# A change to a kernel

A Trainium2 kernel in Tile. Each change is traced through the code before it is run; then its result is given, and at the end why.

## The inputs

From the reference program:

~~~python
D_MODEL = 1024
BATCH = 1
SEQ = 512
DEPTH = 2
CHUNK = 64
Q_BLOCK = 128
N_MEM = 256
N_A_LAYERS = DEPTH // 2
N_B_LAYERS = DEPTH - N_A_LAYERS
EPS = 1e-6
M_HEADS = 4
M_HEAD_DIM = D_MODEL // M_HEADS
M_WIDTH = M_HEADS * M_HEAD_DIM
CONV_W = 4
B_HEADS = 8
QK_NOPE = 128
QK_ROPE = 64
QK_HEAD = QK_NOPE + QK_ROPE
V_HEAD = 128
B_WIDTH = B_HEADS * V_HEAD
Q_LORA = 384
KV_LORA = 256
ROPE_THETA = 10000.0
MEM_HEADS = 4
MEM_HEAD_DIM = 128
MEM_WIDTH = MEM_HEADS * MEM_HEAD_DIM
A_IN = 2 * M_WIDTH + 3 * M_WIDTH + 2 * M_HEADS + 2 * MEM_WIDTH
B_IN = Q_LORA + B_WIDTH + 2 * MEM_WIDTH
A_MIX = M_WIDTH + MEM_WIDTH
B_MIX = B_WIDTH + MEM_WIDTH
kernel_name = "yoco_mlstm_mla_memory_trunk"
~~~

The reference program's inputs, by name, type and shape:

~~~text
x: float32 [1, 512, 1024]
mem: float32 [1, 256, 1024]
positions: int32 [1, 512]
a_norm: float32 [1, 1024]
a_w_in: float32 [1, 1024, 6152]
a_conv_w: float32 [1, 4, 2048]
a_conv_b: float32 [1, 2048]
a_ig_bias: float32 [1, 4]
a_fg_bias: float32 [1, 4]
a_h_norm: float32 [1, 1024]
a_w_out: float32 [1, 1536, 1024]
b_norm: float32 [1, 1024]
b_w_in: float32 [1, 1024, 2432]
b_q_lat_norm: float32 [1, 384]
b_w_q_up: float32 [1, 384, 1536]
b_q_gain: float32 [1, 192]
b_w_out: float32 [1, 1536, 1024]
kv_norm: float32 [1024]
w_kv_a: float32 [1024, 320]
kv_lat_norm: float32 [256]
w_kv_b: float32 [256, 2048]
k_gain: float32 [192]
mem_norm: float32 [1024]
mem_w_kv: float32 [2, 1024, 1024]
mem_q_gain: float32 [2, 128]
mem_k_gain: float32 [2, 128]
~~~

## The kernel

This version passes the check below.

~~~python
from contextlib import ExitStack
import concourse.bass as bass
import concourse.tile as tile
from concourse import mybir
from concourse._compat import with_exitstack
from concourse.masks import make_identity
F32 = mybir.dt.float32
F32R = mybir.dt.float32r
I32 = mybir.dt.int32
BF16 = mybir.dt.bfloat16
AF = mybir.ActivationFunctionType
ALU = mybir.AluOpType
AX = mybir.AxisListType
P = 128
S = 512
NT = 4
D = 1024
KT = 8
NM = 256
EPS = 1e-6
_PV = {}
_n = 0
for _name, _w in (("an", 8), ("bn", 8), ("kvn", 8), ("mn", 8), ("cw", 64), ("cb", 16), ("hn", 8),
                  ("qlg", 3), ("kvlg", 2), ("mqg", 2), ("mkg", 2), ("qgn", 1), ("kgn", 1), ("gb", 1),
                  ("qgr", 64), ("kgr", 64), ("inv", 32)):
    _PV[_name] = _n
    _n += _w
NPV = _n
NS2 = 6
ROUND = 1.5 * 2.0 ** 23
TURN = (5.112087819725275e-08, 3.2437010161333668e-12, -2.4743378162384033e-05, -1.0299422801979132e-09)
TWO_PI = (6.283203125, -1.7881393432617188e-05, 6.357301909411278e-08)
PI = 3.1415925
def weave(main, side, plan=()):
    for i, _ in enumerate(main):
        for _ in range(plan[i] if i < len(plan) else 1):
            next(side, None)
    for _ in side:
        pass
def chain(*gens):
    for g in gens:
        yield from g
def drain(g):
    for _ in g:
        pass
@with_exitstack
def trunk(ctx: ExitStack, tc: tile.TileContext, pv_d, pos_d, x_d, memT_d, wmem_d, wg_d, wa_d, woa_d,
          wkva_d, wql_d, wb_d, wkvb_d, wqup_d, wob_d, out_d):
    nc = tc.nc
    V, A, G, PE = nc.vector, nc.scalar, nc.gpsimd, nc.tensor
    cp = ctx.enter_context(tc.tile_pool(name="cp", bufs=1))
    wp = ctx.enter_context(tc.tile_pool(name="wp", bufs=1))
    sp = ctx.enter_context(tc.tile_pool(name="sp", bufs=1))
    dp = ctx.enter_context(tc.tile_pool(name="dp", bufs=1, space=bass.MemoryType.DRAM))
    pp = ctx.enter_context(tc.tile_pool(name="pp", bufs=1, space=bass.MemoryType.PSUM))
    cnt = [0]
    def nm(s):
        cnt[0] += 1
        return f"{s}_{cnt[0]}"
    def st(shape, tag, bufs=1, dt=F32):
        return sp.tile(shape, dt, tag=tag, bufs=bufs, name=nm(tag))
    def tiny(shape, dt=F32):
        return sp.tile(shape, dt, tag="tiny", bufs=40, name=nm("tiny"))
    def s2(shape=(P, 512)):
        return st(list(shape), "s2", NS2)
    def acc(shape=(P, 512)):
        return pp.tile(list(shape), F32, tag="acc", bufs=4, name=nm("acc"))
    def att(shape=(P, 512)):
        return pp.tile(list(shape), F32, tag="att", bufs=2, name=nm("att"))
    def tps(shape=(P, 512)):
        return pp.tile(list(shape), F32, tag="tp", bufs=2, name=nm("tp"))
    pv = cp.tile([P, NPV], F32, name="pv")
    pos = cp.tile([P, NT], I32, name="pos")
    ident = cp.tile([P, P], F32, name="ident")
    mhalf = cp.tile([P, 16], F32, name="mhalf")
    one = cp.tile([P, 1], F32, name="one")
    make_identity(nc, ident)
    G.memset(mhalf, -0.5)
    G.memset(one, 1.0)
    warm = cp.tile([P, 1], F32, name="warm")
    A.activation(warm, one, AF.Exp)
    wps = tps([P, P])
    for _ in range(20):
        PE.transpose(wps, ident, ident)
    def col(name, i=0):
        o = _PV[name] + i
        return pv[:, o:o + 1]
    def split(hi, lo, src, scale=None, eng=V):
        if scale is None:
            A.activation(hi, src, AF.Copy)
            eng.tensor_tensor(out=lo, in0=src, in1=hi.bitcast(F32), op=ALU.subtract)
        else:
            A.activation(hi, src, AF.Identity, scale=scale)
            V.scalar_tensor_tensor(out=lo, in0=src, scalar=scale, in1=hi.bitcast(F32),
                                   op0=ALU.mult, op1=ALU.subtract)
    on_pool = iter(())
    def load(src, nk, ncol, gain=None, pieces=1, raw=None):
        n = nk * ncol
        if raw is None:
            raw = wp.tile([P, 1024], F32, tag="wr", bufs=2, name=nm("wr"))
            nc.sync.dma_start(raw[:, :n], src)
        hi = wp.tile([P, 1024], F32R, tag="wh", bufs=2, name=nm("wh"))
        lo = wp.tile([P, 1024], F32R, tag="wl", bufs=2, name=nm("wl"))
        r3 = raw[:, :n].rearrange("p (k c) -> p k c", k=nk)
        if gain is not None:
            G.tensor_tensor(out=r3, in0=r3, in1=gain.unsqueeze(2).broadcast_to([P, nk, ncol]), op=ALU.mult)
        for i in range(pieces):
            ps_ = slice(i * n // pieces, (i + 1) * n // pieces)
            split(hi[:, ps_], lo[:, ps_], raw[:, ps_], eng=G if next(on_pool, False) else V)
        return (hi[:, :n].rearrange("p (k c) -> p k c", k=nk), lo[:, :n].rearrange("p (k c) -> p k c", k=nk))
    def prod(items, start, stop):
        left = {}
        for it in items:
            left[id(it[0])] = left.get(id(it[0]), 0) + 1
        seen = set()
        for ps, a_, w_, lhs in items:
            for x in a_:
                PE.matmul(ps, x if lhs else w_[0], w_[0] if lhs else x,
                          start=start and id(ps) not in seen, stop=False)
                seen.add(id(ps))
        for ps, a_, w_, lhs in items:
            left[id(ps)] -= 1
            PE.matmul(ps, a_[0] if lhs else w_[1], w_[1] if lhs else a_[0], start=False,
                      stop=stop and left[id(ps)] == 0)
    def prod_tok(pss, act, w, nk, k0, first, last, done=None):
        n = len(pss)
        step = 1 if last else 2
        for t0 in range(0, n, step):
            prod([(pss[t], act(k0 + k, t), w[k] if isinstance(w, list) else sub(w, slice(None), k), True)
                  for t in range(t0, min(n, t0 + step)) for k in range(nk)], first, last)
            if last and done:
                done(t0, pss[t0])
            if step == 2 or t0 % 2 == 1:
                yield
    def sub(pair, *idx):
        return (pair[0][idx], pair[1][idx])
    def rpow(out, ss, mul, add, n):
        t = tiny([P, n])
        G.tensor_scalar(t, ss, mul, add, op0=ALU.mult, op1=ALU.add)
        G.tensor_tensor(out=out, in0=t, in1=mhalf[:, :n], op=ALU.pow)
    def sqsum(src, accum, scale=1.0):
        j = st([P, 512], "junk", 1, BF16)
        A.activation(j[:, :src.shape[-1]], src, AF.Square, scale=scale, accum_out=accum)
    def proj_T(w, hT, ps):
        for k in range(0, KT, 4):
            prod([(ps, sub(hT, slice(None), j), sub(w, slice(None), j), False) for j in range(k, k + 4)],
                 k == 0, k == 4)
            yield
    def rows(hT, k, t):
        return sub(hT, slice(None), k, slice(t * P, (t + 1) * P))
    def silu2(out, src, t=None):
        t = s2() if t is None else t
        A.activation(t, src, AF.Tanh, scale=0.5)
        V.scalar_tensor_tensor(out=out, in0=t, scalar=1.0, in1=src, op0=ALU.add, op1=ALU.mult)
    rs_mem = cp.tile([P, 2], F32, name="rs_mem")
    gg = cp.tile([P, 3], F32, name="gg")
    def load_memT(stats, between=None):
        his, los, sqs = [], [], []
        for q in range(4):
            raw = st([P, 2, NM], "s2", NS2)
            if q % 2 == 0:
                his.append(st([P, 4, NM], "qk", 4, F32R))
                los.append(st([P, 4, NM], "qk", 4, F32R))
            nc.sync.dma_start(raw, memT_d[:, q * 2:q * 2 + 2])
            if between:
                between(q)
            for k in range(2):
                i = (q % 2) * 2 + k
                split(his[-1][:, i], los[-1][:, i], raw[:, k], col("mn", q * 2 + k))
            if stats:
                sq = st([P, 2, NM], "u4", 5)
                G.tensor_tensor(out=sq, in0=raw, in1=raw, op=ALU.mult)
                if sqs:
                    G.tensor_tensor(out=sq, in0=sq, in1=sqs[-1], op=ALU.add)
                sqs.append(sq)
        def tok(k, t):
            i = (slice(None), k % 4, slice(t * P, (t + 1) * P))
            return his[k // 4][i], los[k // 4][i]
        def norm():
            ps = tps([P, 2])
            for t in range(2):
                for k in range(2):
                    PE.matmul(ps[:, t:t + 1], sqs[-1][:, k, t * P:(t + 1) * P], one, start=k == 0, stop=k == 1)
            ss = tiny([P, 2])
            V.tensor_copy(ss, ps)
            rpow(rs_mem, ss, 1.0 / D, EPS, 2)
        return tok, norm
    def mem_kv(l, mT, mkT, mv, preload=None):
        for half in range(2):
            pss = [acc(), acc()]
            for c in range(4):
                i = half * 4 + c
                raw = preload[i] if preload else None
                w = raw if isinstance(raw, tuple) else load(wmem_d[l, i], 2, 512, raw=raw)
                yield from prod_tok(pss, mT, w, 2, 2 * c, c == 0, c == 3)
            if half == 0:
                ss = tiny([P, 2, 4])
                r = tiny([P, 2, 4])
                mks = []
                for t in range(2):
                    mk = s2()
                    mks.append(mk)
                    A.activation(mk, pss[t], AF.Identity, scale=rs_mem[:, t:t + 1])
                    for h in range(4):
                        sqsum(mk[:, h * P:(h + 1) * P], ss[:, t, h:h + 1])
                rpow(r.rearrange("p a b -> p (a b)"), ss.rearrange("p a b -> p (a b)"), 1.0 / P, EPS, 8)
                for t in range(2):
                    for h in range(4):
                        hs = slice(h * P, (h + 1) * P)
                        G.tensor_scalar(mks[t][:, hs], mks[t][:, hs], r[:, t, h:h + 1], None, op0=ALU.mult)
            else:
                for t in range(2):
                    split(mv[0][:, t], mv[1][:, t], pss[t], rs_mem[:, t:t + 1])
                for t in range(2):
                    tp = tps([P, 4, P])
                    for h in range(4):
                        PE.transpose(tp[:, h], mks[t][:, h * P:(h + 1) * P], ident)
                    ts_ = slice(t * P, (t + 1) * P)
                    split(mkT[0][:, :, ts_], mkT[1][:, :, ts_], tp, gg[:, l:l + 1])
    def mem_proj(groups, w_d, hT, gain, tag, mu, extra=None):
        mq = [(st([P, 2, S], *tag[0], F32R), st([P, 2, S], *tag[1], F32R)) for _ in range(2)]
        sz = [st([P, 2, S], *tag[0]) for _ in range(2)]
        rq = st([P, NT, 4], "rq", 1)
        ss = tiny([P, NT, 4])
        mu.extend((mq, sz, rq))
        qs = [s2() for _ in range(NT)]
        h0 = 0
        for ncol, chunks in groups:
            nh = ncol // P
            pss = [acc() for _ in range(NT)]
            def evac(t, ps, h0=h0, nh=nh):
                q = qs[t][:, h0 * P:(h0 + nh) * P]
                A.activation(q, ps[:, :nh * P], AF.Copy)
                for h in range(nh):
                    sqsum(q[:, h * P:(h + 1) * P], ss[:, t, h0 + h:h0 + h + 1])
                if ps.shape[-1] > nh * P:
                    extra(t, ps[:, nh * P:])
            for src, k0, nk in chunks:
                w = load(src, nk, ncol, None if gain is None else pv[:, _PV[gain] + k0:_PV[gain] + k0 + nk])
                yield from prod_tok([ps[:, :ncol] for ps in pss], lambda k, t: rows(hT, k, t), w, nk, k0,
                                    k0 == 0, k0 + nk == KT, evac)
            h0 += nh
        rpow(rq.rearrange("p a b -> p (a b)"), ss.rearrange("p a b -> p (a b)"), 1.0, P * EPS, 16)
        for c in range(4):
            w = load(w_d[c], KT, P, None if gain is None else pv[:, _PV[gain]:_PV[gain] + KT])
            ps = acc()
            yield from proj_T(w, hT, ps)
            silu2(sz[c // 2][:, c % 2], ps)
            tp = tps([P, 4, P])
            for h in range(4):
                PE.transpose(tp[:, h], qs[c][:, h * P:(h + 1) * P], ident)
            for j in range(2):
                split(mq[j][0][:, :, c * P:(c + 1) * P], mq[j][1][:, :, c * P:(c + 1) * P], tp[:, 2 * j:2 * j + 2])
            yield
    def softmax_rows(rows_, rq):
        n = len(rows_)
        mx = tiny([P, n])
        for j, ps in enumerate(rows_):
            V.tensor_reduce(mx[:, j:j + 1], ps, axis=AX.X, op=ALU.max)
        nb = tiny([P, n])
        V.scalar_tensor_tensor(out=nb, in0=mx, scalar=-1.0, in1=rq, op0=ALU.mult, op1=ALU.mult)
        pr = s2([P, 512])
        out = []
        sm = tiny([P, n])
        o = 0
        for j, ps in enumerate(rows_):
            out.append(pr[:, o:o + ps.shape[-1]])
            o += ps.shape[-1]
            A.activation(out[j], ps, AF.Exp, bias=nb[:, j:j + 1], scale=rq[:, j:j + 1], accum_out=sm[:, j:j + 1])
        V.reciprocal(sm, sm)
        for j in range(n):
            V.tensor_scalar(out[j], out[j], sm[:, j:j + 1], None, op0=ALU.mult)
        return out
    def gate_out(yT, row, ps, sz):
        y = s2()
        V.scalar_tensor_tensor(out=y, in0=ps, scalar=0.5, in1=sz, op0=ALU.mult, op1=ALU.mult)
        split(yT[0][:, row], yT[1][:, row], y)
    def mem_attn(mu, mkT, mv, yT):
        mq, sz, rq = mu
        prs, pTs = {}, {}
        def scores(h):
            prs[h] = []
            for j in range(2):
                ps = att([P, 2, 256])
                for t in range(2):
                    tt = 2 * j + t
                    prod([(ps[:, t], sub(mq[h // 2], slice(None), h % 2, slice(tt * P, (tt + 1) * P)),
                           sub(mkT, slice(None), h), True)], True, True)
                prs[h] += softmax_rows([ps[:, 0], ps[:, 1]], rq[:, 2 * j:2 * j + 2, h])
        def trans(h):
            pT = st([P, 2, S], "s4", 2, F32R), st([P, 2, S], ("gt", "z4")[h % 2], 1, F32R)
            for kt in range(2):
                tp = tps()
                for t in range(NT):
                    PE.transpose(tp[:, t * P:(t + 1) * P], prs[h][t][:, kt * P:(kt + 1) * P], ident)
                split(pT[0][:, kt], pT[1][:, kt], tp)
            pTs[h] = pT
        def values(h):
            ps = att()
            prod([(ps, sub(pTs[h], slice(None), kt), sub(mv, slice(None), kt, slice(h * P, (h + 1) * P)), False)
                  for kt in range(2)], True, True)
            gate_out(yT, 8 + h, ps, sz[h // 2][:, h % 2])
        for i in range(6):
            if 0 <= i - 1 < 4:
                trans(i - 1)
            if i < 4:
                scores(i)
            if 0 <= i - 2 < 4:
                values(i - 2)
            yield
    def load_x(src, eng, space=None, between=None):
        xs = []
        for half in range(2):
            ts = []
            for j in range(2):
                if between:
                    between(half * 2 + j)
                t_ = st([P, 2, 512], "u4", 5) if space is None else space[:, half * 2 + j]
                eng.dma_start(t_, src[j * 256:(j + 1) * 256, half * 512:(half + 1) * 512]
                              .rearrange("(t p) c -> p t c", p=P))
                ts += [t_[:, 0], t_[:, 1]]
            xs.append(ts)
        return xs
    def out_proj(w_d, yT, done):
        for half in range(2):
            pss = [acc() for _ in range(NT)]
            for c in range(6):
                w = load(w_d[half * 6 + c], 2, 512)
                yield from prod_tok(pss, lambda k, t: rows(yT, (8, 9, 10, 11, 0, 1, 2, 3, 4, 5, 6, 7)[k], t), w, 2, 2 * c,
                                    c == 0, c == 5, lambda t, ps: done(half, t, ps))
    A.dma_start(pv, pv_d)
    A.dma_start(pos, pos_d)
    tabs = cp.tile([P, 4, NT, 64], F32, name="tabs")
    def rope_tables():
        posf = tiny([P, NT])
        V.tensor_copy(posf, pos)
        ang = s2([P, NT, 32])
        for t in range(NT):
            V.tensor_scalar(ang[:, t], pv[:, _PV["inv"]:_PV["inv"] + 32], posf[:, t:t + 1], None, op0=ALU.mult)
        a = ang.rearrange("p a b -> p (a b)")
        wk = st([P, 6, P], "s4", 2)
        a0, r, t1, t2, g, a1 = (wk[:, i] for i in range(6))
        def rnd(out, src, mag=1.0):
            V.tensor_scalar(out, src, ROUND * mag, ROUND * mag, op0=ALU.add, op1=ALU.subtract)
        def tt(out, x, y, op):
            V.tensor_tensor(out=out, in0=x, in1=y, op=op)
        def fma(out, x, c, y):
            V.scalar_tensor_tensor(out=out, in0=x, scalar=c, in1=y, op0=ALU.mult, op1=ALU.add)
        rnd(a0, a, 2.0 ** 23)
        tt(t1, a, a0, ALU.subtract)
        rnd(a1, t1, 2.0 ** 14)
        tt(r, t1, a1, ALU.subtract)
        V.tensor_scalar(t1, a0, TURN[0], None, op0=ALU.mult)
        rnd(t2, t1)
        tt(g, t1, t2, ALU.subtract)
        fma(g, a0, TURN[1], g)
        V.tensor_scalar(t1, a1, TURN[2], None, op0=ALU.mult)
        rnd(t2, t1)
        tt(t1, t1, t2, ALU.subtract)
        tt(g, g, t1, ALU.add)
        fma(g, a1, TURN[3], g)
        rnd(t2, g)
        tt(g, g, t2, ALU.subtract)
        def reduce():
            V.tensor_scalar(t1, r, 0.15915494309189535, None, op0=ALU.mult)
            rnd(t1, t1)
            for c in TWO_PI:
                fma(r, t1, -c, r)
        reduce()
        fma(r, g, 6.283185307179586, r)
        reduce()
        V.tensor_scalar(r, r, PI, -PI, op0=ALU.min, op1=ALU.max)
        A.activation(a0, r, AF.Abs)
        V.tensor_scalar(a0, a0, -1.0, 1.5707963267948966, op0=ALU.mult, op1=ALU.add)
        A.activation(wk[:, 2:4], wk[:, 0:2], AF.Sin)
        cs = t1.rearrange("p (a b) -> p a b", a=NT)
        sn = t2.rearrange("p (a b) -> p a b", a=NT)
        for i, gname in enumerate(("qgr", "kgr")):
            o = _PV[gname]
            g1 = pv[:, o:o + 32].unsqueeze(1).broadcast_to([P, NT, 32])
            g2 = pv[:, o + 32:o + 64].unsqueeze(1).broadcast_to([P, NT, 32])
            tt(tabs[:, 2 * i, :, 0:32], cs, g1, ALU.mult)
            tt(tabs[:, 2 * i, :, 32:64], cs, g2, ALU.mult)
            V.tensor_scalar(a1, t2, -1.0, None, op0=ALU.mult)
            tt(tabs[:, 2 * i + 1, :, 0:32], a1.rearrange("p (a b) -> p a b", a=NT), g2, ALU.mult)
            tt(tabs[:, 2 * i + 1, :, 32:64], sn, g1, ALU.mult)
    def new_mkv():
        return ((st([P, 4, NM], "mkT", 1, F32R), st([P, 4, NM], "v", 2, F32R)),
                (st([P, 2, 512], "mv", 1, F32R), st([P, 2, 512], "v", 2, F32R)))
    V.tensor_tensor(out=gg[:, 0:2], in0=pv[:, _PV["mqg"]:_PV["mqg"] + 2],
                    in1=pv[:, _PV["mkg"]:_PV["mkg"] + 2], op=ALU.mult)
    V.tensor_tensor(out=gg[:, 2:3], in0=col("qgn"), in1=col("kgn"), op=ALU.mult)
    wraw = st([P, 6, 1024], "yTh"), st([P, 6, 1024], "yTl")
    pre = [wraw[0][:, i] for i in range(6)] + [wraw[1][:, i] for i in range(2)]
    def early(q):
        if q != 2:
            nc.sync.dma_start(pre[min(q, 2)], wmem_d[0, min(q, 2)])
        if q < 2:
            pre[q] = load(None, 2, 512, pieces=2, raw=pre[q])
    mT, mnorm = load_memT(True, early)
    mkT, mv = new_mkv()
    hT = (st([P, KT, S], "hTh", 1, F32R), st([P, KT, S], "hTl", 1, F32R))
    yT = (st([P, 12, S], "yTh", 1, F32R), st([P, 12, S], "yTl", 1, F32R))
    def x_prep(xs, hT):
        rs = tiny([P, NT])
        sa = tiny([P, 2, NT])
        for half in range(2):
            for t in range(NT):
                if t % 2:
                    j = st([P, 512], "m4", 1, BF16)
                    V.scalar_tensor_tensor(out=j, in0=xs[half][t], scalar=1.0, in1=xs[half][t], op0=ALU.mult,
                                           op1=ALU.mult, accum_out=sa[:, half, t:t + 1])
                else:
                    sqsum(xs[half][t], sa[:, half, t:t + 1])
        V.tensor_tensor(out=sa[:, 0], in0=sa[:, 0], in1=sa[:, 1], op=ALU.add)
        rpow(rs, sa[:, 0], 1.0 / D, EPS, NT)
        for half in range(2):
            for t in range(NT):
                if half and t % 2:
                    A.activation(xs[half][t], xs[half][t], AF.Copy, scale=rs[:, t:t + 1])
                else:
                    V.tensor_scalar(xs[half][t], xs[half][t], rs[:, t:t + 1], None, op0=ALU.mult)
        yield
        for k in range(KT):
            tp = tps()
            for t in range(NT):
                PE.transpose(tp[:, t * P:(t + 1) * P], xs[k // 4][t][:, (k % 4) * P:(k % 4 + 1) * P], ident)
            split(hT[0][:, k], hT[1][:, k], tp, col("an", k))
            if k % 2:
                yield
    def rest(j):
        if j < 3:
            nc.sync.dma_start(pre[3 + j], wmem_d[0, 3 + j])
    xs = load_x(x_d, nc.sync, wraw[1][:, 2:6].rearrange("p a (b c) -> p a b c", b=2), rest)
    for i in range(6, 8):
        nc.sync.dma_start(pre[i], wmem_d[0, i])
    kv0 = mem_kv(0, mT, mkT, mv, pre)
    xp = x_prep(xs, hT)
    for _ in range(3):
        next(kv0)
    mnorm()
    next(xp)
    weave(kv0, xp)
    bcol = cp.tile([P, NT, 4, 4], F32, name="bcol")
    em = cp.tile([P, NT, 4], F32, name="em")
    m4 = st([P, S], "m4")
    gtk = st([P, NT, 36], "s4", 2)
    G.memset(gtk, 0.0)
    def gate_cols(t, ps):
        V.tensor_copy(gtk[:, t, 0:4], ps[:, 0:4])
        V.tensor_copy(gtk[:, t, 32:36], ps[:, 4:8])
    def gates():
        ps = tps([36, S])
        for t in range(NT):
            PE.transpose(ps[:, t * P:(t + 1) * P], gtk[:, t], ident)
        gw = st([36, 2, S], "s4", 2)
        fr = gw[32:36, 0]
        e = gw[32:36, 1]
        A.activation(fr, ps[32:36], AF.Identity, bias=pv[32:36, _PV["gb"]:_PV["gb"] + 1])
        A.activation(e, fr, AF.Abs)
        A.activation(e, e, AF.Exp, scale=-1.0)
        A.activation(e, e, AF.Ln, bias=one[32:36])
        lf = s2([4, S])
        V.scalar_tensor_tensor(out=lf, in0=fr, scalar=0.0, in1=e, op0=ALU.min, op1=ALU.subtract)
        ir = s2([4, S])
        A.activation(ir, ps[0:4], AF.Identity, bias=pv[0:4, _PV["gb"]:_PV["gb"] + 1])
        mask = s2([4, S])
        V.memset(mask, 1.0)
        V.memset(mask.rearrange("p (a b) -> p a b", a=NT)[:, :, 0:1], 0.0)
        b = s2([4, S])
        V.tensor_tensor_scan(b, mask, lf, 0.0, op0=ALU.mult, op1=ALU.add)
        R = s2([P, S])
        V.memset(R, 0.0)
        V.tensor_tensor(out=R[0:4], in0=ir, in1=b, op=ALU.subtract)
        b3 = b.rearrange("p (a b) -> p a b", a=NT)
        T = tiny([4, 3, 4])
        V.tensor_copy(T[:, 0], b3[:, :, P - 1])
        V.tensor_tensor(out=T[:, 1, 0:3], in0=T[:, 0, 0:3], in1=T[:, 0, 1:4], op=ALU.add)
        V.tensor_tensor(out=T[:, 2, 0:2], in0=T[:, 1, 0:2], in1=T[:, 0, 2:4], op=ALU.add)
        V.memset(mask, 0.0)
        V.tensor_copy(mask.rearrange("p (a b) -> p a b", a=NT)[:, 1:4, 0], T[:, 0, 0:3])
        V.tensor_tensor_scan(ir, mask, R[0:4], 0.0, op0=ALU.add, op1=ALU.max)
        R3 = R.rearrange("p (a b) -> p a b", a=NT)
        for k in range(1, 4):
            n = NT - k
            V.tensor_tensor(out=R3[32 * k:32 * k + 4, 0:n], in0=R3[0:4, 0:n],
                            in1=T[:, k - 1, 0:n].unsqueeze(2).broadcast_to([4, n, P]), op=ALU.add)
        for h in range(4):
            G.dma_start(m4[32 * h:32 * h + 1, :], ir[h:h + 1, :])
        V.scalar_tensor_tensor(out=lf, in0=b, scalar=-1.0, in1=ir, op0=ALU.mult, op1=ALU.subtract)
        V.tensor_scalar(lf, lf, 85.0, None, op0=ALU.min)
        tp = tps([P, NT, P])
        for c in range(NT):
            PE.transpose(tp[:, c], R[:, c * P:(c + 1) * P], ident)
        for k in range(4):
            V.tensor_copy(bcol[:, :, k], tp[:, :, 32 * k:32 * k + 4])
        tp = tps([P, NT, 4])
        for c in range(NT):
            PE.transpose(tp[:, c], lf[:, c * P:(c + 1) * P], ident[0:4, 0:4])
        A.activation(em, tp, AF.Exp)
    heads = [{} for _ in range(4)]
    def a_qk(h):
        i0 = 4 + 20 * (h // 2) + 12 * (h % 2)
        r = 4 + 2 * (h % 2)
        for n, name in enumerate("qk"):
            heads[h][name] = st([P, 2, S], "qk", 4, F32R), yT[n][:, r:r + 2]
        for i in range(4):
            w = load(wa_d[i0 + i], KT, P)
            ps = acc()
            yield from proj_T(w, hT, ps)
            j = (8 if i >= 2 else 0) + 2 * h + i % 2
            tmp = st([P, 2, S], "kl")
            raw, u = tmp[:, 0], tmp[:, 1]
            A.activation(raw, ps, AF.Copy)
            V.tensor_scalar(u, raw, col("cw", 48 + j), col("cb", j), op0=ALU.mult, op1=ALU.add)
            for d in range(1, 4):
                V.scalar_tensor_tensor(out=u[:, d:], in0=raw[:, :S - d], scalar=col("cw", (3 - d) * 16 + j),
                                       in1=u[:, d:], op0=ALU.mult, op1=ALU.add)
            silu2(u, u, raw)
            hi, lo = heads[h]["qk"[i // 2]]
            split(hi[:, i % 2], lo[:, i % 2], u)
            yield
    def tok_proj(i0, evac):
        pss = [acc() for _ in range(NT)]
        for c in range(4):
            w = load(wa_d[i0 + c], 2, 512)
            yield from prod_tok(pss, lambda k, t: rows(hT, k, t), w, 2, 2 * c, c == 0, c == 3, evac)
    def a_v(pr):
        vs = []
        for j in range(2):
            v = st([P, NT, 258], "v", 2, F32R), st([P, NT, 256], "u4", 5, F32R)
            G.memset(v[0][:, :, 256:258].bitcast(F32), 1.0)
            heads[2 * pr + j]["v"] = v
            vs.append(v)
        def evac(t, ps):
            for j in range(2):
                split(vs[j][0][:, t, 0:256], vs[j][1][:, t], ps[:, j * 256:(j + 1) * 256])
        yield from tok_proj(8 + 20 * pr, evac)
    def a_oz(h):
        gt = st([P, NT, 256], ("gt", "z4")[h % 2])
        heads[h]["g"] = gt
        def evac(t, ps):
            th = s2()
            A.activation(th, ps, AF.Tanh, scale=0.5)
            V.scalar_tensor_tensor(out=th[:, 256:], in0=th[:, 256:], scalar=1.0, in1=ps[:, 256:],
                                   op0=ALU.add, op1=ALU.mult)
            V.scalar_tensor_tensor(out=gt[:, t], in0=th[:, :256], scalar=1.0, in1=th[:, 256:],
                                   op0=ALU.add, op1=ALU.mult)
        yield from tok_proj(4 + 20 * (h // 2) + (8, 16)[h % 2], evac)
    OFF = (0, 512, 896, 1152)
    def blk(c, i):
        o = OFF[c] + (i - c) * P
        return slice(o, o + P)
    def a_attn(h):
        q, k, v, gt = (heads[h][n] for n in "qkvg")
        mb = s2()
        G.partition_broadcast(mb, m4[32 * h:32 * h + 1, :])
        ph = st([P, 1280], "e", 1, F32R)
        pl = st([P, 896], "u4", 5, F32R), st([P, 384], "u4", 5, F32R)
        def low(c, i):
            o = blk(c, i).start - (0 if c < 2 else 896)
            return pl[c // 2][:, o:o + P]
        for c in range(NT):
            n = (NT - c) * P
            e = s2()
            G.tensor_scalar(e[:, :P], mb[:, c * P:(c + 1) * P], -1.0, bcol[:, c, 0, h:h + 1], op0=ALU.mult, op1=ALU.add)
            G.affine_select(e[:, :P], e[:, :P], pattern=[[1, P]], compare_op=ALU.is_ge, fill=-1.0e5, base=0,
                            channel_multiplier=-1)
            A.activation(e[:, :P], e[:, :P], AF.Exp)
            for i in range(c + 1, NT):
                A.activation(e[:, (i - c) * P:(i - c + 1) * P], mb[:, i * P:(i + 1) * P], AF.Exp,
                             bias=bcol[:, c, i - c, h:h + 1], scale=-1.0)
            ps = att()
            m = max(n, 256)
            pm = ps[:, :m]
            prod([(pm, sub(k, slice(None), d, slice(c * P, (c + 1) * P)), sub(q, slice(None), d, slice(S - m, S)), True)
                  for d in range(2)], True, True)
            V.scalar_tensor_tensor(out=e[:, :n], in0=ps[:, m - n:m], scalar=1.0 / 64.0, in1=e[:, :n], op0=ALU.mult,
                                   op1=ALU.mult)
            o = OFF[c] - (0 if c < 2 else 896)
            split(ph[:, OFF[c]:OFF[c] + n], pl[c // 2][:, o:o + n], e[:, :n])
            if c == 1:
                yield
        yield
        num = st([P, NT, 258], "s4", 2)
        ss = tiny([P, NT])
        for i in range(NT):
            ps = att()
            for c in range(i + 1):
                PE.matmul(ps[:, :258], ph[:, blk(c, i)], v[0][:, c], start=c == 0, stop=False)
                PE.matmul(ps[:, :258], low(c, i), v[0][:, c], start=False, stop=False)
                PE.matmul(ps[:, :256], ph[:, blk(c, i)], v[1][:, c], start=False, stop=c == i)
            A.activation(num[:, i], ps[:, :258], AF.Copy)
            sqsum(num[:, i, 0:256], ss[:, i:i + 1])
            if i == 1:
                yield
        den = tiny([P, NT])
        V.scalar_tensor_tensor(out=den, in0=num[:, :, 256], scalar=-1.0, in1=num[:, :, 256], op0=ALU.mult, op1=ALU.max)
        V.tensor_tensor(out=den, in0=den, in1=em[:, :, h], op=ALU.max)
        V.reciprocal(den, den)
        V.tensor_tensor(out=ss, in0=ss, in1=den, op=ALU.mult)
        V.tensor_tensor(out=ss, in0=ss, in1=den, op=ALU.mult)
        r = tiny([P, NT])
        rpow(r, ss, 1.0 / 256, EPS, NT)
        V.scalar_tensor_tensor(out=r, in0=den, scalar=0.25, in1=r, op0=ALU.mult, op1=ALU.mult)
        for i in range(NT):
            V.scalar_tensor_tensor(out=num[:, i, 0:256], in0=num[:, i, 0:256], scalar=r[:, i:i + 1], in1=gt[:, i],
                                   op0=ALU.mult, op1=ALU.mult)
        yield
        yield
        for d in range(2):
            tp = tps()
            for i in range(NT):
                PE.transpose(tp[:, i * P:(i + 1) * P], num[:, i, d * P:(d + 1) * P], ident)
            row = 2 * h + d
            split(yT[0][:, row], yT[1][:, row], tp, col("hn", row))
        yield
    wqa = [(264, [(wg_d[:, k0 * 264:(k0 + nk) * 264], k0, nk) for k0, nk in ((0, 3), (3, 3), (6, 2))]),
           (256, [(wa_d[c], 4 * c, 4) for c in range(2)])]
    wa_d = wa_d[2:]
    mu = []
    on_pool = iter((False,) * 9 + (True,) * 8)
    drain(mem_proj(wqa, wa_d, hT, None, (("u4", 5), ("qk", 4)), mu, gate_cols))
    gates()
    weave(chain(a_qk(0), a_v(0), a_oz(0)), mem_attn(mu, mkT, mv, yT), (1, 0) * 6)
    weave(chain(a_qk(1), a_oz(1)), a_attn(0))
    rope_tables()
    weave(chain(a_qk(2), a_v(1), a_oz(2)), a_attn(1))
    weave(chain(a_qk(3), a_oz(3)), a_attn(2))
    x1 = []
    x1_d = dp.tile([S, D], F32, name="x1_d")
    ss1 = cp.tile([P, NT, 2], F32, name="ss1")
    def a_done(half, t, ps):
        V.tensor_tensor(out=x1[half][t], in0=ps, in1=x1[half][t], op=ALU.add)
        sqsum(x1[half][t], ss1[:, t, half:half + 1])
        nc.sync.dma_start(x1_d[t * P:(t + 1) * P, half * 512:(half + 1) * 512], x1[half][t])
    op = out_proj(woa_d, yT, a_done)
    at = a_attn(3)
    next(at)
    for i in range(12):
        next(op)
        next(at, None)
        if i == 3:
            x1.extend(load_x(x_d, nc.sync))
    drain(at)
    mT, _ = load_memT(False)
    drain(op)
    mkT, mv = new_mkv()
    kv1 = mem_kv(1, mT, mkT, mv)
    hT = (st([P, KT, S], "hTh", 1, F32R), st([P, KT, S], "hTl", 1, F32R))
    yT = (st([P, 12, S], "yTh", 1, F32R), st([P, 12, S], "yTl", 1, F32R))
    def b_prep():
        for t in range(NT):
            s1 = tiny([P, 1])
            V.tensor_tensor(out=s1, in0=ss1[:, t, 0:1], in1=ss1[:, t, 1:2], op=ALU.add)
            rs = tiny([P, 1])
            rpow(rs, s1, 1.0 / D, EPS, 1)
            for half in range(2):
                xn = s2()
                V.tensor_scalar(xn, x1[half][t], rs, None, op0=ALU.mult)
                tp = tps([P, 4, P])
                for k in range(4):
                    PE.transpose(tp[:, k], xn[:, k * P:(k + 1) * P], ident)
                split(hT[0][:, half * 4:half * 4 + 4, t * P:(t + 1) * P],
                      hT[1][:, half * 4:half * 4 + 4, t * P:(t + 1) * P], tp)
            yield
    weave(kv1, b_prep())
    sspe = cp.tile([P, NT], F32, name="sspe")
    ckT, qlT = [], []
    def new_lat(n):
        ts = [st([P, 2, S], "u4", 5, F32R) for _ in range(n)]
        if n == 2:
            return [[t_[:, k] for k in range(2)] for t_ in ts]
        return [[ts[0][:, 0], ts[0][:, 1], ts[1][:, 0]], [ts[2][:, 0], ts[2][:, 1], ts[1][:, 1]]]
    class Latent:
        def __init__(self, w_d, ncol, gain, n, dstT, gname):
            self.w_d, self.ncol, self.gain, self.n, self.dstT, self.gname = w_d, ncol, gain, n, dstT, gname
        def mm(self):
            self.pss = [acc() for _ in range(NT)]
            for c in range(4):
                w = load(self.w_d[c], 2, self.ncol, pv[:, _PV[self.gain] + 2 * c:_PV[self.gain] + 2 * c + 2])
                yield from prod_tok([ps[:, :self.ncol] for ps in self.pss], lambda k, t: rows(hT, k, t), w, 2, 2 * c,
                                    c == 0, c == 3)
        def evac(self):
            ss = tiny([P, NT])
            if self.ncol == 320:
                e = st([P, NT, 320], "e")
                self.cs = [e[:, t] for t in range(NT)]
            else:
                self.cs = [s2() for _ in range(NT)]
            for t in range(NT):
                c_ = self.cs[t]
                A.activation(c_[:, :self.ncol], self.pss[t][:, :self.ncol], AF.Copy)
                sqsum(c_[:, :self.n], ss[:, t:t + 1])
                if self.ncol > self.n:
                    sqsum(c_[:, self.n:self.ncol], sspe[:, t:t + 1])
            r = tiny([P, NT])
            rpow(r, ss, 1.0 / self.n, EPS, NT)
            for t in range(NT):
                c_ = self.cs[t][:, :self.n]
                V.tensor_scalar(c_, c_, r[:, t:t + 1], None, op0=ALU.mult)
        def trans(self):
            self.dstT.extend(new_lat(self.n // P))
            for k in range(self.n // P):
                tp = tps()
                for t in range(NT):
                    PE.transpose(tp[:, t * P:(t + 1) * P], self.cs[t][:, k * P:(k + 1) * P], ident)
                split(self.dstT[0][k], self.dstT[1][k], tp, col(self.gname, k))
    lk = Latent(wkva_d, 320, "kvn", 256, ckT, "kvlg")
    lq = Latent(wql_d, 384, "bn", 384, qlT, "qlg")
    def rope(out, src, ti, tmp, tab):
        G.tensor_tensor(out=out, in0=src, in1=tab(2 * ti, 0, 64), op=ALU.mult)
        G.tensor_tensor(out=tmp[..., 0:32], in0=src[..., 32:64], in1=tab(2 * ti + 1, 0, 32), op=ALU.mult)
        G.tensor_tensor(out=tmp[..., 32:64], in0=src[..., 0:32], in1=tab(2 * ti + 1, 32, 64), op=ALU.mult)
        G.tensor_tensor(out=out, in0=out, in1=tmp, op=ALU.add)
    kb = st([P, NT, 64], "m4")
    kl = st([P, 2, S], "kl", 1, F32R)
    G.memset(kl[64:128, 0].bitcast(F32), 0.0)
    G.memset(kl[0:64, 1].bitcast(F32), 0.0)
    def latents():
        yield from lk.mm()
        lk.evac()
        for t in range(NT):
            rope(kb[:, t], lk.cs[t][:, 256:320], 1, st([P, 64], "qt", 2), lambda i, a, b, t=t: tabs[:, i, t, a:b])
        m = lq.mm()
        for _ in range(6):
            yield next(m)
        lk.trans()
        yield from m
        lq.evac()
        yield
        lq.trans()
    mu = []
    drain(mem_proj([(512, [(wb_d[c], 2 * c, 2) for c in range(4)])], wb_d[4:8], hT, "bn",
                   (("qk", 4), ("u4", 5)), mu))
    weave(latents(), mem_attn(mu, mkT, mv, yT), (1, 0) * 6)
    pairs = {}
    def lat(c, k, t):
        return c[0][k][:, t * P:(t + 1) * P], c[1][k][:, t * P:(t + 1) * P]
    def b_z(p, c):
        d = pairs.setdefault(p, {})
        if c == 0:
            d["z"] = st([P, 2, S], ("z4", "mv")[p % 2])
        sz = d["z"]
        w = load(wb_d[8 + 2 * p + c], KT, P, pv[:, _PV["bn"]:_PV["bn"] + KT])
        ps = acc()
        yield from proj_T(w, hT, ps)
        silu2(sz[:, c], ps)
        yield
    def b_kv(p):
        d = pairs.setdefault(p, {})
        kns = st([P, NT, 256], "s4", 2)
        krs = s2([P, NT, P])
        d["v"] = vt = st([P, NT, 256], ("gt", "mkT")[p % 2])
        d["ks"] = kns, krs
        w = load(wkvb_d[p], 2, 512)
        for t in range(NT):
            ps = acc()
            prod([(ps, lat(ckT, k, t), sub(w, slice(None), k), True) for k in range(2)], True, True)
            V.tensor_copy(kns[:, t], ps[:, 0:256])
            A.activation(vt[:, t], ps[:, 256:512], AF.Copy)
            ss = tiny([P, 2])
            for h in range(2):
                sqsum(kns[:, t, h * P:(h + 1) * P], ss[:, h:h + 1])
            V.tensor_scalar(ss, ss, sspe[:, t:t + 1], None, op0=ALU.add)
            r2 = tiny([P, 2])
            rpow(r2, ss, 1.0 / 192, EPS, 2)
            for h in range(2):
                hs = slice(h * P, (h + 1) * P)
                V.tensor_scalar(kns[:, t, hs], kns[:, t, hs], r2[:, h:h + 1], None, op0=ALU.mult)
                G.tensor_scalar(krs[:, t, h * 64:(h + 1) * 64], kb[:, t], r2[:, h:h + 1], None, op0=ALU.mult)
            yield
    def b_T(p, name, h):
        d = pairs[p]
        main, rp = d["ks" if name == "k" else "qs"]
        tp = tps()
        if h < 2:
            pair = d.setdefault(name + "n", [])
            pair.append(st([P, 2, S], "qk", 4, F32R))
            for t in range(NT):
                PE.transpose(tp[:, t * P:(t + 1) * P], main[:, t, h * P:(h + 1) * P], ident)
            split(pair[h][:, 0], pair[h][:, 1], tp, gg[:, 2:3] if name == "k" else None)
            return
        d[name + "r"] = r = st([P, 2, S], "v", 2, F32R)
        for t in range(NT):
            PE.transpose(tp[:, t * P:(t + 1) * P], rp[:, t], ident)
        for h in range(2):
            hs, other = slice(h * 64, (h + 1) * 64), slice(64 - h * 64, 128 - h * 64)
            A.activation(r[hs, h], tp[hs], AF.Copy)
            if name == "k":
                V.tensor_copy(r[other, h], tp[hs])
            V.tensor_tensor(out=(kl[hs, h] if name == "k" else r[other, h]), in0=tp[hs], in1=r[hs, h].bitcast(F32),
                            op=ALU.subtract)
    def b_q(p):
        d = pairs[p]
        d["rq"] = rqp = st([P, NT, 2], "rqp", 2)
        w = load(wqup_d[p][:, 0:768], 2, 384), load(wqup_d[p][:, 768:1152], 1, 384)
        qns = st([P, NT, 256], "s4", 2)
        qrs = s2([P, NT, P])
        d["qs"] = qns, qrs
        ssq = tiny([P, NT, 2])
        for t in range(NT):
            ps = acc([P, 384])
            prod([(ps, lat(qlT, k, t), sub(w[k // 2], slice(None), k % 2), True) for k in range(3)], True, True)
            p3 = ps.rearrange("p (a b) -> p a b", a=2)
            V.tensor_copy(qns[:, t].rearrange("p (a b) -> p a b", a=2), p3[:, :, 0:P])
            qx = st([P, 2, 64], "qx", 2)
            A.activation(qx, p3[:, :, P:192], AF.Copy)
            for h in range(2):
                sqsum(p3[:, h], ssq[:, t, h:h + 1])
            rope(qrs[:, t].rearrange("p (a b) -> p a b", a=2), qx, 0, st([P, 2, 64], "qt", 2),
                 lambda i, a, b, t=t: tabs[:, i, t, a:b].unsqueeze(1).broadcast_to([P, 2, b - a]))
            yield
        rpow(rqp.rearrange("p a b -> p (a b)"), ssq.rearrange("p a b -> p (a b)"), 1.0, 192 * EPS, 8)
    def b_attn(p):
        kn, qn, kh, qr, vt, sz, rqp = (pairs[p][n] for n in ("kn", "qn", "kr", "qr", "v", "z", "rq"))
        prs, pTs = {}, {}
        def scores(h, tiles):
            ps = acc() if p < 3 and tiles[0] == 2 else att()
            views = []
            for j, i in enumerate(tiles):
                n = (i + 1) * P
                m = max(n, 256)
                qs = slice(i * P, (i + 1) * P)
                pt = ps[:, j * 256:j * 256 + m]
                prod([(pt, (qn[h][:, 0, qs], qn[h][:, 1, qs]), (kn[h][:, 0, :m], kn[h][:, 1, :m]), True)],
                     True, False)
                PE.matmul(pt, qr[:, h, qs], kh[:, h, :m], start=False, stop=False)
                PE.matmul(pt, qr[:, h, qs], kl[:, h, :m], start=False, stop=True)
                V.memset(pt[0:64, n - 64:n], -1.0e30)
                views.append(pt[:, :n])
            prs[h, tiles] = softmax_rows(views, rqp[:, tiles[0]:tiles[-1] + 1, h])
        def trans(h, tiles):
            if tiles[0] == 0:
                pTs[h] = st([P, 1280], "e", 1)
            tp = tps()
            n = 0
            for i, pr in zip(tiles, prs[h, tiles]):
                for c in range(i + 1):
                    PE.transpose(tp[:, n:n + P], pr[:, c * P:(c + 1) * P], ident)
                    n += P
            o = tiles[0] * (tiles[0] + 1) // 2 * P
            if tiles[0] == 2:
                A.activation(pTs[h][:, o:o + n], tp[:, :n], AF.Copy)
            else:
                V.tensor_copy(pTs[h][:, o:o + n], tp[:, :n])
        def values(h):
            ps = att()
            for i in range(NT):
                for c in range(i + 1):
                    o = (i * (i + 1) // 2 + c) * P
                    PE.matmul(ps[:, i * P:(i + 1) * P], vt[:, c, h * P:(h + 1) * P], pTs[h][:, o:o + P],
                              start=c == 0, stop=c == i)
            gate_out(yT, 2 * p + h, ps, sz[:, h])
        units = [(h, tiles) for h in range(2) for tiles in ((0, 1), (2,), (3,))]
        lag = 2
        for n in range(len(units) + lag + 1):
            if n < len(units):
                scores(*units[n])
            if 0 <= n - lag < len(units):
                trans(*units[n - lag])
            m = n - lag - 1
            if m >= 0 and m % 3 == 2:
                values(m // 3)
            yield
    def b_pair(p):
        yield from b_kv(p)
        yield from b_q(p)
        todo = [(n, h) for h in range(3) for n in "kq"]
        for _ in chain(b_z(p, 0), b_z(p, 1)):
            yield
            b_T(p, *todo.pop(0))
    drain(b_pair(0))
    for p in range(1, 4):
        weave(b_pair(p), b_attn(p - 1), (0,) * 5)
    x1 = load_x(x1_d, nc.sync)
    def b_done(half, t, ps):
        o = s2()
        V.tensor_tensor(out=o, in0=ps, in1=x1[half][t], op=ALU.add)
        A.dma_start(out_d[t * P:(t + 1) * P, half * 512:(half + 1) * 512], o)
    with tc.manual_schedule(engines={mybir.EngineType.PE}):
        weave(out_proj(wob_d, yT, b_done), b_attn(3), (0,1,1,1,1,1,1,1,2))
_OUTS = [((1, S, D), 'float32')]
def _pack(i):
    import numpy as np
    def c(a):
        return np.ascontiguousarray(a)
    def cols(v):
        v = np.asarray(v, dtype=np.float32).reshape(-1, P)
        return v.T
    def chunk(w, k0, nk, c0, nc_):
        b = w[k0 * P:(k0 + nk) * P, c0:c0 + nc_].reshape(nk, P, nc_)
        return b.transpose(1, 0, 2).reshape(P, nk * nc_)
    f = {k: np.asarray(v) for k, v in i.items()}
    gb = np.zeros((P, 1), np.float32)
    gb[0:4, 0] = f["a_ig_bias"][0]
    gb[32:36, 0] = f["a_fg_bias"][0]
    inv = (10000.0 ** (-np.arange(0, 64, 2, dtype=np.float64) / 64)).astype(np.float32)
    qg, kg = f["b_q_gain"][0], f["k_gain"]
    def rep(v):
        return np.broadcast_to(v, (P, v.shape[0]))
    pv = np.concatenate([
        cols(f["a_norm"][0]), cols(f["b_norm"][0]), cols(f["kv_norm"]), cols(f["mem_norm"]),
        cols(f["a_conv_w"][0]), cols(f["a_conv_b"][0]), cols(f["a_h_norm"][0]), cols(f["b_q_lat_norm"][0]),
        cols(f["kv_lat_norm"]), cols(f["mem_q_gain"]), cols(f["mem_k_gain"]), cols(qg[:128]), cols(kg[:128]), gb,
        rep(qg[128:]), rep(kg[128:]), rep(inv)], axis=1)
    assert pv.shape == (P, NPV)
    r = {}
    r["pv"] = c(pv)
    r["pos"] = c(f["positions"][0].reshape(NT, P).T)
    r["x"] = c(f["x"][0])
    r["memT"] = c(f["mem"][0].T.reshape(KT, P, NM).transpose(1, 0, 2))
    r["wmem"] = c(np.stack([np.stack([chunk(f["mem_w_kv"][l], 2 * k, 2, half * 512, 512)
                                      for half in range(2) for k in range(4)]) for l in range(2)]))
    wa = f["a_w_in"][0]
    r["wg"] = c(chunk(np.concatenate([wa[:, 5128:5384], wa[:, 5120:5128]], axis=1), 0, KT, 0, 264))
    ch = [chunk(wa, 4 * k, 4, 5384, 256) for k in range(2)]
    ch += [chunk(wa, 0, KT, 5640 + t * P, P) for t in range(4)]
    def qk(h):
        return [chunk(wa, 0, KT, base + h * 256 + t * P, P) for base in (0, 1024) for t in range(2)]
    def oz(h):
        w = np.concatenate([wa[:, 3072 + h * 256:3328 + h * 256], wa[:, 4096 + h * 256:4352 + h * 256]], axis=1)
        return [chunk(w, 2 * k, 2, 0, 512) for k in range(4)]
    for pr in range(2):
        ch += qk(2 * pr)
        ch += [chunk(wa, 2 * k, 2, 2048 + pr * 512, 512) for k in range(4)]
        ch += oz(2 * pr) + qk(2 * pr + 1) + oz(2 * pr + 1)
    r["wa"] = c(np.stack(ch))
    def wout(w):
        return c(np.stack([chunk(w, (8, 10, 0, 2, 4, 6)[cc], 2, half * 512, 512)
                           for half in range(2) for cc in range(6)]))
    r["woa"] = wout(f["a_w_out"][0])
    r["wkva"] = c(np.stack([chunk(f["w_kv_a"], 2 * k, 2, 0, 320) for k in range(4)]))
    wb = f["b_w_in"][0]
    r["wql"] = c(np.stack([chunk(wb, 2 * k, 2, 0, 384) for k in range(4)]))
    ch = [chunk(wb, 2 * k, 2, 384 + 1024, 512) for k in range(4)]
    for t in range(4):
        ch.append(chunk(wb, 0, KT, 384 + 1024 + 512 + t * P, P))
    for t in range(8):
        ch.append(chunk(wb, 0, KT, 384 + t * P, P))
    r["wb"] = c(np.stack(ch))
    kvb = f["w_kv_b"].reshape(256, 4, 2, 2, P).transpose(0, 1, 3, 2, 4).reshape(256, 2048)
    r["wkvb"] = c(np.stack([chunk(kvb, 0, 2, p * 512, 512) for p in range(4)]))
    r["wqup"] = c(np.stack([chunk(f["b_w_q_up"][0], 0, 3, p * 384, 384) for p in range(4)]))
    r["wob"] = wout(f["b_w_out"][0])
    return r
def kernel(**inputs):
    import numpy as _np
    import concourse.bacc as _bacc
    import concourse.tile as _tile
    from concourse import mybir as _mybir
    from concourse.bass_utils import run_bass_kernel_spmd as _run
    nc = _bacc.Bacc("TRN2", target_bir_lowering=False, num_devices=1)
    packed = _pack(inputs)
    arrays, args = {}, []
    for name in ("pv", "pos", "x", "memT", "wmem", "wg", "wa", "woa", "wkva", "wql", "wb", "wkvb", "wqup",
                 "wob"):
        a = packed[name]
        arrays[f"in_{name}_dram"] = a
        args.append(nc.dram_tensor(f"in_{name}_dram", a.shape, _mybir.dt.from_np(a.dtype), kind="ExternalInput").ap())
    args.append(nc.dram_tensor("out_0_dram", (S, D), _mybir.dt.from_np(_np.dtype("float32")),
                               kind="ExternalOutput").ap())
    with _tile.TileContext(nc, schedule_with_timeline_sim=True) as tc:
        trunk(tc, *args)
    r = _run(nc, [arrays], core_ids=[0])
    return r.results[0]["out_0_dram"].reshape(1, S, D)
~~~

## The check

Each version is built for the chip and then run in the instruction-level simulator with its race detector on. The run must end, and the outputs must be finite and agree with the reference within bounds. A version can fail by a data race, a semaphore race, a deadlock, NaN or inf, wrong values, a read of memory that it has not written, or a refusal by the build. The simulator fills memory that was never written with NaN and refuses most reads of bytes that still belong to an earlier tile. Tile gives a tile its slot at its first write; tiles of one tag take their slots in the order in which the code first writes them, while other ready work may be reordered; a deadlock over slots is found when the kernel is built.

## Change 1, to the kernel above

~~~diff
--- before.py
+++ after.py
@@ -788,7 +788,7 @@
             hs, other = slice(h * 64, (h + 1) * 64), slice(64 - h * 64, 128 - h * 64)
             A.activation(r[hs, h], tp[hs], AF.Copy)
             if name == "k":
-                V.tensor_copy(r[other, h], tp[hs])
+                V.tensor_copy(r[other, h], r[hs, h])
             V.tensor_tensor(out=(kl[hs, h] if name == "k" else r[other, h]), in0=tp[hs], in1=r[hs, h].bitcast(F32),
                             op=ALU.subtract)
     def b_q(p):
@@ -827,8 +827,9 @@
                      True, False)
                 PE.matmul(pt, qr[:, h, qs], kh[:, h, :m], start=False, stop=False)
                 PE.matmul(pt, qr[:, h, qs], kl[:, h, :m], start=False, stop=True)
-                V.memset(pt[0:64, n - 64:n], -1.0e30)
                 views.append(pt[:, :n])
+            for v in views:
+                V.memset(v[0:64, -64:], -1.0e30)
             prs[h, tiles] = softmax_rows(views, rqp[:, tiles[0]:tiles[-1] + 1, h])
         def trans(h, tiles):
             if tiles[0] == 0:
@@ -871,15 +872,15 @@
             yield
             b_T(p, *todo.pop(0))
     drain(b_pair(0))
-    for p in range(1, 4):
-        weave(b_pair(p), b_attn(p - 1), (0,) * 5)
+    weave(b_pair(1), b_attn(0), (0,) * 5)
     x1 = load_x(x1_d, nc.sync)
     def b_done(half, t, ps):
         o = s2()
         V.tensor_tensor(out=o, in0=ps, in1=x1[half][t], op=ALU.add)
         A.dma_start(out_d[t * P:(t + 1) * P, half * 512:(half + 1) * 512], o)
     with tc.manual_schedule(engines={mybir.EngineType.PE}):
-        weave(out_proj(wob_d, yT, b_done), b_attn(3), (0,1,1,1,1,1,1,1,2))
+        weave(chain(*(b_pair(p) for p in range(2, 4)), out_proj(wob_d, yT, b_done)),
+              chain(*(b_attn(p) for p in range(1, 4))), ((0,) * 5 + (1,) * 9) * 3)
 _OUTS = [((1, S, D), 'float32')]
 def _pack(i):
     import numpy as np
~~~

### Trace

1. Hunks in order.
   - `b_T`: for k, the V copy into `r[other, h]` now reads `r[hs, h]` (SBUF, float32r, tag "v") instead of `tp[hs]` (PSUM).
   - `scores`: the mask memsets move after the matmuls of all tiles and use `v[0:64, -64:]` on the views; PSUM tags "att"/"acc".
   - Tail: the p = 2, 3 iterations leave their loop; `x1 = load_x(x1_d, nc.sync)` (tag "u4", 4 tiles) now precedes them; pairs 2 and 3 with attentions 1 to 3 join `out_proj` in one weave under the PE manual schedule, with plan `((0,) * 5 + (1,) * 9) * 3`.

2. Does the new copy read written bytes of the right value? `A.activation(r[hs, h], tp[hs], AF.Copy)` writes exactly `r[hs, h]` just above it, and Tile tracks that read-after-write. There is one input, in SBUF, output in partitions 64–127 for h = 0 (0–63 for h = 1), same 64 rows. The duplicate becomes the same rounded high part. For k, the subtract then writes `kl[hs, h]`, not `r[other, h]`, so nothing overwrites the copy. This hunk is sound.

3. Do the masks still hit the right columns? For tiles (0, 1): views are `ps[:, 0:128]` and `ps[:, 256:512]`. `-64:` gives columns 64–127 and 448–511, the old `n - 64:n`. Could the second group's `start=True` disturb the first? It clears has_written bits over the bank, not data, as the Trainium skill's PSUM page states, and the first group is complete by then. The memsets precede `softmax_rows`, and same-bank engine accesses are serialized by Tile. Closed.

4. Does the early `x1` load jam tag "u4" (5 slots)? `ckT` holds 2 tiles and `qlT` 3, all read through `b_q(3)`, so x1's first writes must wait for their release. No other u4 tile is first written afterwards, and x1 is read only in `b_done`. Weight loads later on the sync engine do not need u4 slots, and other ready work may be scheduled ahead of a tile waiting for a slot. No cycle is shown by the printed lines.

5. Yield counts. `b_kv` yields 4, `b_q` 4, two `b_z` 3 each (two from `proj_T`, one of its own): 14 per pair. `b_attn` has 6 + 2 + 1 = 9 yields. So the plan of 5 zeros plus 9 ones fits each pair exactly.
   - Main items 0–13 are pair 2, with attention 1 stepped at 5–13.
   - Items 14–27 are pair 3. The last `b_T` of pair 2 is emitted on entering item 14; attention 2 steps at 19–27, after it. Its reads of `pairs[2]` are all made.
   - Item 28 on is `out_proj`; attention 3 steps after out items 5–13.

   The s2 load at peak is krs, qrs, three `pr` and one y: 6 of 6, as in the earlier weave.

6. Is yT complete when `out_proj` reads it? Each chunk yields twice: non-last chunks at t0 = 0, 2; the last at t0 = 1, 3. So chunk c covers out items 2c and 2c + 1. The row list gives c = 0, 1 rows 8–11 and c = 2, 3, 4 rows 0–5, all written by memory attention and attentions 0–2. Chunk c = 5 uses entries 10 and 11, rows 6 and 7, at out items 10 and 11.

7. Who writes rows 6 and 7? `gate_out(yT, 2 * p + h, ps, sz[:, h])` with p = 3, from `values(m // 3)` at m = n − 3 = 2 and 5, that is n = 5 and n = 8. Steps n = 0–4 follow out items 5–9; n = 5 follows item 10; n = 8 follows item 13. `weave` advances main before side, so item 10 emits matmuls on rows 6 and 7 with neither written, and item 11 reads row 7 unwritten. The old plan `(0,1,1,1,1,1,1,1,2)` had all nine steps done after item 8, before item 10.

8. Could other code have filled those bytes? The layer-B `yT` is a fresh tile of tags "yTh"/"yTl", written only by `gate_out`. Its rows 6 and 7 carry bytes left by the layer-A tile in the one slot. Dependencies follow trace order, so the later split becomes a write after these reads and cannot supply them. PE order is also fixed by the manual schedule.

9. Weighing: hunks one and two hold, and the u4 move only delays x1. The certain fault is half 0, chunk 5 of the output projection reading rows 6 and 7 of `yT` before their first write, on every schedule. The forecast is a refused read of bytes still belonging to an earlier tile; a slot deadlock at build is the lesser possibility.

Verdict before the run: it reads memory that it has not written, or goes out of bounds (chance of passing: 3 in 100).

### Result

The version read memory that it had not written, or went out of bounds.

~~~text
RuntimeError: Attempt to read data for sbuf tensor yTh_626_3857 (id: 500) accessed memory that's potentially conflicting with
  - yTh_26_172 (line 61, id: 39)
~~~

## Trying a fix

Steps 7 and 8 found this fault: yTh_626_3857 is layer B's `yT`, yTh_26_172 the layer-A tile in its slot. The third plan period paces attention 3 too late for rows 6 and 7. A repair must finish all nine steps before out item 10, keeping the joined weave.

~~~diff
--- before.py
+++ after.py
@@ -881,5 +881,5 @@
     with tc.manual_schedule(engines={mybir.EngineType.PE}):
         weave(chain(*(b_pair(p) for p in range(2, 4)), out_proj(wob_d, yT, b_done)),
-              chain(*(b_attn(p) for p in range(1, 4))), ((0,) * 5 + (1,) * 9) * 3)
+              chain(*(b_attn(p) for p in range(1, 4))), ((0,) * 5 + (1,) * 9) * 2 + (0,1,1,1,1,1,1,1,2))
 _OUTS = [((1, S, D), 'float32')]
 def _pack(i):
~~~

Items 0 to 27 keep their pacing. Attention 3 then steps once after each of out items 1 to 7 and twice after item 8, so `values(1)` writes row 7 before item 10 reads it. The remaining risk is a slot deadlock or race in the wider PE manual schedule. Counts in trace order stay within bounds: tag "s2" at most 6 of 6, tag "qk" reused only after its last scores, and "u4" freed by `b_q(3)`. Chance of passing: 91 in 100.

The patched version passed the check.

The run confirms that the plan was the fault: with it mended, the whole of change 1 passes the check; nothing was run on a chip. The patch cures the order of write and read, and adds no more order than the original tail plan had. It gives up only the later pacing of attention 3 over `out_proj`; the joined weave, the early `x1` load and both other hunks stay, none of them tested alone. The code shows no second place to mend.

## Why change 1 failed

The rule is in the check's terms: most reads of bytes that still belong to an earlier tile are refused, this matmul read among them. Tile takes its dependencies in trace order, so a write traced later cannot feed an earlier read. Before the change, the tail's own plan traced both `gate_out` writes ahead of chunk 5.

A chip would be harmed (not run): by the code the matmuls are traced first and would multiply stale layer-A bytes into the output.

The trace in hindsight. Step 7 decided it, and the yields and item numbers of steps 5 to 7 hold on recount: 14 yields per pair, 9 per attention, writes after items 10 and 13, reads at items 10 and 11.

Two phrases are false. Step 5 counts "three `pr` and one y" beside krs and qrs as 6 of 6; in trace order `trans` has read the oldest `pr` before `values` writes its y, so the peak is 5 of 6, within the same bound. Step 4 says "`ckT` holds 2 tiles and `qlT` 3, all read through `b_q(3)`"; `ckT` is last read in `b_kv(3)`, only `qlT` in `b_q(3)`. Neither changes the conclusion.

The lesser doubt, a slot deadlock from the early `x1` load, is settled for the build: the failing version reached the simulator, and the patched version keeps that load and passes. The other hunks, judged sound in steps 2 and 3, also stand in the patched version.

To carry over. When generators are re-woven by a step plan, write out at which main item each side step falls, the default past the plan's end included, and compare the first read of every shared row with the step that writes it.
